# A change to a kernel

A Trainium2 kernel in raw Bass. Each change is traced through the code before it is run; then its result is given, and at the end why.

## The inputs

From the reference program:

~~~python
D_MODEL = 1024
BATCH = 1
SEQ = 256
DEPTH = 2
MLSTM_INNER = 2 * D_MODEL
MLSTM_HEADS = 4
MLSTM_HEAD_DIM = MLSTM_INNER // MLSTM_HEADS
MLSTM_CONV = 4
QKV_BLOCK = 4
MLSTM_CHUNK = 128
S5_GROUP = 16
S5_GROUPS = D_MODEL // S5_GROUP
S5_STATE = 64
S5_CHUNK = 128
DT_MIN = 0.001
DT_MAX = 0.1
D_FF = 2816
N_EXPERTS = 8
TOP_K = 2
N_EVEN = (DEPTH + 1) // 2
N_ODD = DEPTH // 2
DEEPNORM_ALPHA = (2 * DEPTH) ** 0.25
DEEPNORM_BETA = (8 * DEPTH) ** -0.25
LN_EPS = 1e-5
GRID_W = 64
CTX_LEN = 256
N_MIXERS = 3
EPS = 1e-6
ROPE_BASE = 10000.0
Q_BLOCK = 128
N_MOD = 6
MLA_HEADS = 8
MLA_NOPE = 128
MLA_ROPE = 64
MLA_V = 128
MLA_Q_RANK = 384
MLA_KV_RANK = 256
HG_HEADS = 8
HG_DK = D_MODEL // HG_HEADS
HG_DV = D_MODEL // HG_HEADS
HG_CHUNK = 64
DF_HEADS = 8
DF_DQK = D_MODEL // (2 * DF_HEADS)
DF_DV = 2 * DF_DQK
D_FF_2 = -(-(8 * D_MODEL) // (3 * 256)) * 256
N_MLA = (DEPTH + N_MIXERS - 1) // N_MIXERS
N_HG = (DEPTH + N_MIXERS - 2) // N_MIXERS
N_DF = DEPTH // N_MIXERS
def setup_inputs(seed=0):
    out = dict(first_inputs(seed))
    for name, value in second_inputs(seed + 1).items():
        if name != "x":
            out[name + "_2"] = value
    return out
def setup_inputs(seed=0):
    import zlib
    import numpy as np
    out = dict(_drawn_inputs(seed))
    spreads = {}
    factors = {'ada_b': 3.279,
     'ln_mix_g': 2.729,
     'ln_mix_b': 2.83,
     'ln_ffn_g': 2.924,
     'ln_ffn_b': 2.824,
     'mlstm_conv_b': 6.962,
     'mlstm_norm_w': 8.0,
     'mlstm_skip': 8.0,
     's5_lambda_re': 64.0,
     's5_lambda_im': 40.512,
     's5_b_re': 64.0,
     's5_b_im': 64.0,
     's5_c_re': 46.016,
     's5_c_im': 64.0,
     's5_log_dt': 55.424,
     's5_b_glu': 6.132,
     'norm1_w_2': 7.053,
     'norm2_w_2': 6.452,
     'mla_q_norm_w_2': 8.0,
     'mla_kv_norm_w_2': 8.0,
     'mla_qn_w_2': 8.0,
     'mla_qr_w_2': 8.0,
     'mla_kn_w_2': 8.0,
     'mla_kr_w_2': 8.0,
     'hg_o_norm_w_2': 27.082}
    for name, (base, spread) in spreads.items():
        noise = np.random.default_rng([zlib.crc32(name.encode()), seed]).standard_normal(out[name].shape)
        drawn = base * np.exp(spread * noise) if base else spread * noise
        out[name] = jnp.asarray(drawn.astype(out[name].dtype))
    for name, factor in factors.items():
        out[name] = (out[name] * factor).astype(out[name].dtype)
    return out
~~~

## The kernel

This version passes the check below. Parts that the changes do not touch are left out, as marked.

~~~python
from contextlib import ExitStack
import numpy as np
import concourse.bass as bass
from concourse import mybir
P = 128
F32 = mybir.dt.float32
ALU = mybir.AluOpType
ACT = mybir.ActivationFunctionType
AX = mybir.AxisListType
D = 1024
T = 256
DC = D // P
# ... lines 13 to 30 left out
AH = 8
# ... lines 32 to 44 left out
def shape_constants():
    p = np.arange(P)
    parts = {}
    def put(name, a):
        full = np.zeros((P, a.shape[1]), np.float32)
# ... lines 50 to 59 left out
    put("before", np.tile((np.arange(NE)[None] < np.arange(NE)[:, None]).reshape(1, -1), (P, 1)))
# ... lines 61 to 162 left out
def build_program(nc, w, const, out):
    _, cols = shape_constants()
    tile_of, job_of = reserve(TILES), reserve(JOBS)
    with ExitStack() as ctx:
        signals = {}
        def S(name):
            if name not in signals:
                signals[name] = ctx.enter_context(nc.semaphore(name))
            return signals[name]
# ... lines 172 to 196 left out
        ident, ones = c_("ident"), c_("ones")
# ... lines 198 to 206 left out
        def wait_free(pe, j, it=None, per=0):
            if it is not None or j // NB > 0:
                pe.wait_ge(bank_out[j % NB], val(j // NB, it, per // NB))
        def wait_full(eng, j, it=None, per=0):
            eng.wait_ge(bank_full[j % NB], val(j // NB + 1, it, per // NB))
        def full(ins, j):
            ins.then_inc(bank_full[j % NB], 1)
        def out_of(ins, j):
            ins.then_inc(bank_out[j % NB], 1)
        def wait_out(eng, j, it=None, per=0):
            eng.wait_ge(bank_out[j % NB], val(j // NB + 1, it, per // NB))
        def bank(j):
            return psum[:, j % NB, :]
# ... lines 220 to 304 left out
        xtok = zs.rearrange("p c t -> p (c t)")[:, 0:2 * D].rearrange("p (a d) -> p a d", a=2)
# ... lines 306 to 355 left out
        ye = sb("ye", [P, D], work)
# ... lines 357 to 371 left out
        T2 = 2 * T
        a2 = sb("a2", [P, DC, T2], second)
        ctxT = sb("ctxT", [P, DC, T], second)
        norm_gain = sb("norm_gain", [P, DC, 2], second)
        halves = (xT, ctxT)
        work = ExitStack()
        qn = sb("qn", [P, AH, T2], work)
        qr = sb("qr", [P, AH, T2], work)
        kn = sb("kn", [P, AH, T2], work)
        vtok = sb("vtok", [P, 4, D], work)
        cq = sb("cq", [P, 3, T2], work)
        ckv = sb("ckv", [P, 2, T2], work)
        kr = sb("kr", [P, 1, T2], work)
        nstat = sb("nstat", [P, 2, T2], work)
        prob = sb("prob", [P, 2, 3, T2], work)
        smax = sb("smax", [P, 2, 16], work)
        work.close()
        nsq = prob[:, 0]
# ... lines 390 to 396 stand in the diff
        def item_at(kind, h):
            return MLA_ITEMS.index((kind, h, 1))
        def rope_bank(i):
            return psum[:, NB + i % 4, 0:T]
        def turned_rope(i):
            return kr[0:ROPE, 0, 0:T] if i == 0 else qr[0:ROPE, i - 1, 0:T]
# ... lines 403 to 405 left out
        def item_of(m):
            kind, h, n = MLA_ITEMS[m]
            rows = ROPE if kind in ("qr", "kr") else P
            weight = {"cq": "mla_q_norm_w_2", "ckv": "mla_kv_norm_w_2", "kr": "mla_kr_w_2", "qn": "mla_qn_w_2",
                      "qr": "mla_qr_w_2", "kn": "mla_kn_w_2"}[kind]
# ... lines 411 to 413 left out
        hid2 = sb("hid2", [P, FC, T2], work)
# ... lines 415 to 423 left out
        rms_sq_hg = x_rows.rearrange("p r t -> p (r t)").rearrange("p (c t) -> p c t", t=T2)
# ... lines 425 to 451 left out
        lf = sb("lf", [P, 2, AH, T2], work)
        kf = sb("kf", [P, 2, AH, T2], work)
        itok = sb("itok", [P, 4, D], work)
# ... lines 455 to 460 left out
        ek = ctxT
# ... lines 462 to 470 left out
        def att_blocks(g, cross):
            s, t = (1, 0) if cross else (0, 0)
            at = s * AH * T2 + 2 * g * T2 + T + t
            return span(lf, at, [[T2, 2], [(-1 if cross else 1) * AH * T2 + P, 2], [1, P]])
# ... lines 475 to 485 left out
        hid3 = ctxT[:, 0:4].rearrange("p (b a) t -> p b a t", a=2)
        sil3 = ctxT[:, 4:8].rearrange("p (b a) t -> p b a t", a=2)
# ... lines 488 to 492 left out
        out_tok = ework2.rearrange("p k h t -> p (k h t)")[:, 0:2 * D].rearrange("p (a d) -> p a d", a=2)
        block = ctx.enter_context(nc.Block())
        @block.sync
        def _(sp):
            def load(t, width, shape, src, it=None, per=0):
                if it is not None or t >= RING:
                    sp.wait_ge(tile_begun, val(t - RING + 2, it, per))
# ... lines 500 to 502 left out
                sp.dma_start(dst, src).then_inc(loaded[t % RING], 16)
# ... lines 504 to 506 left out
            def load_rows(t, mat, k0, it=None, per=0):
                src = mat[bass.ds(k0, 2 * P)].rearrange("(c p) n -> p c n", p=P)
                load(t, 2 * D, [("p (c n) -> p c n", dict(c=2))], src, it, per)
            def ada(t0, mat, n0, tiles):
                def body(it, j):
                    s = step_of(it, j // 2, 3)
                    load_cols(t0 + j, mat, s * BANK + n0, BANK, k0=4 * (j % 2), kc=4, it=it, per=6)
                for j in range(6):
                    body(None, j)
                if tiles // 6 >= 2:
                    with sp.Fori(1, tiles // 6) as it:
# ... lines 518 to 521 left out
            def ffn(t0, gate, up, down, steps=FSTEPS):
                def pair(t, s, it):
                    e = s // FSTEPS if steps > FSTEPS else 0
                    for i, mat in enumerate((gate, up)):
                        rows = mat[bass.ds(e * D, D)] if steps > FSTEPS else mat
                        load_cols(t + i, rows, (s % FSTEPS) * 256, 256, it=it, per=6)
                pair(t0, 0, None)
                def body(it, j):
                    s = step_of(it, j, 2)
                    t = t0 + 2 + 3 * j
                    pair(t, s + 1, it)
                    load_rows(t + 2, down, s * 256, it=it, per=6)
                repeat(sp, steps - 1, 2, body)
                load_rows(t0 + 3 * steps - 1, down, (steps - 1) * 256)
            def stage_prep():
                sp.wait_ge(S("prow_zero"), 1)
                for dst, src in prow_dmas[0:FIRST_PARAMS]:
                    sp.dma_start(dst, src).then_inc(S("first_params_in"), 16)
            def stage_ada0():
                ada(tile_of["ada_a"], w["ada_w"][0], 0, 8)
            def stage_mlstm():
                t0 = tile_of["m_in"]
                for j in range(16):
                    load_cols(t0 + j, w["mlstm_w_in"][0], 256 * j, 256)
                    if j == 3:
                        for i, name in enumerate(("mlstm_wq", "mlstm_wk", "mlstm_wv")):
                            src = w[name][0].rearrange("(c n) i o -> (n i) c o", n=32)
                            sp.dma_start(qkv_small[:, i], src).then_inc(S("mlstm_small_in"), 16)
                        sp.dma_start(wgates[:], w["mlstm_w_gates"][0].rearrange("(c p) g -> p c g", p=P)
# ... lines 551 to 553 left out
                t0 = tile_of["m_out"]
                for j in range(8):
                    load_cols(t0 + j, w["mlstm_w_out"][0], 256 * (j % 4), 256, k0=8 * (j // 4))
# ... lines 557 to 559 left out
            def stage_s5():
                sp.dma_start(order_[:], const[:, cst.shape[1]:].rearrange("p (i s) -> p i s", i=2)
# ... lines 562 to 564 left out
                t0, glu = tile_of["glu"], w["s5_w_glu"][0]
                for j in range(4):
                    load_cols(t0 + 2 * j, glu, 256 * j, 256)
                    load_cols(t0 + 2 * j + 1, glu, D + 256 * j, 256)
            def stage_moe():
                w13, down = w["moe_w13"][0], w["moe_w2"][0]
                def gate_up_part(t, dst, q, i, g0, n):
                    e, c = chunk_at(q, g0)
                    src = w13[e, 2 * i * P:2 * (i + 1) * P].rearrange("(k p) (u n) -> p k u n", p=P, u=2)
                    for u in range(2):
                        sp.dma_start(dst[:, :, u, g0 * P:(g0 + n) * P], src[:, :, u, c * P:(c + n) * P]
                                     ).then_inc(loaded[t % RING], 16)
                for n, (kind, q, i) in enumerate(EXPERT_TILES):
# ... lines 578 to 581 left out
                        continue
                    sp.wait_ge(tile_begun, t - RING + 2)
                    dst = ring[:, t % RING].rearrange("p (k u n) -> p k u n", k=2, u=2)
                    if two_experts(q):
                        gate_up_part(t, dst, q, i, 0, 2)
# ... lines 587 to 595 stand in the diff
                load_cols(t + 2, mat, 512, 192)
                mat, t = w["mla_w_uq_2"][0], tile_of["mla_uq"]
                for i in range(3):
                    load_cols(t + i, mat, 576 * i, 576 if i < 2 else 384, kc=QR // P)
                mat, t = w["mla_w_ukv_2"][0], tile_of["mla_ukv"]
# ... lines 601 to 604 left out
            def stage_ffn2():
                t0 = tile_of["ffn2"]
                def body(it, j):
                    s = step_of(it, j, 3)
                    load_cols(t0 + 2 * j, w["ffn_w1_2"][0], s * 256, 256, it=it, per=6)
                    load_cols(t0 + 2 * j + 1, w["ffn_w3_2"][0], s * 256, 256, it=it, per=6)
                repeat(sp, FSTEPS, 3, body)
                for i in range(12):
                    k0 = 4 * (i % 6)
                    load_cols(t0 + 22 + i, w["ffn_w2_2"][0], 512 * (i // 6), 512, k0=k0, kc=min(4, FC - k0))
            def stage_hg():
                mat = w["hg_w_in_2"][0]
                for i in range(8):
                    load_cols(tile_of["hg_z"] + i, mat, D + 256 * i, 256)
                for i in range(4):
                    load_cols(tile_of["hg_q"] + i, mat, 256 * i, 256)
                for i in range(4):
                    load_cols(tile_of["hg_i"] + i, mat, 3 * D + 256 * i, 256)
                for i in range(4):
                    load_cols(tile_of["hg_g"] + i, mat, 4 * D + 256 * i, 256)
# ... lines 625 to 628 left out
            def stage_out():
                for g in range(4):
                    c, a = g // 2, g % 2
                    wait_out(sp, job_of["outT"] + g)
                    sp.dma_start(out[0][a * P:(a + 1) * P, c * BANK:(c + 1) * BANK], out_tok[:, a, c * BANK:(c + 1) * BANK]
                                 ).then_inc(S("out_written"), 16)
                sp.wait_ge(S("out_written"), 64)
# ... lines 636 to 647 left out
        def _(pe):
            def mm_pair(t, j, src, kc=DC, start=True, stop_=True, it=None, per_t=0, per_j=0, width=256, before=None):
# ... lines 650 to 661 left out
                full(last, j)
            def stats(j, src, n, width=T, rows=P):
                wait_free(pe, j)
                for k in range(n):
                    last = pe.matmul(bank(j)[0:rows, 0:width], ones[0:rows, 0:rows], src(k), start=k == 0, stop=k == n - 1)
                full(last, j)
            def turn(j, srcs, rows=P):
# ... lines 669 to 673 left out
                full(last, j)
            def ada_step(stage, s, n):
# ... lines 676 to 684 left out
                for k in range(DC):
# ... lines 686 to 688 left out
                    last = pe.matmul(psum[g:g + width, 6, :], held[:, k, at:at + width],
                                     ring[:, (t + k // 4) % RING, (k % 4) * BANK:(k % 4 + 1) * BANK],
                                     start=r == 0 and k < 4, stop=ends and k >= 4, skip_group_check=True)
# ... lines 692 to 702 left out
                last.then_inc(S("mods_full"), 1)
            def token_sums(j, src, n, ready):
                wait_free(pe, j)
                for c in range(DC):
                    ready(c)
# ... lines 708 to 719 stand in the diff
                    last = pe.matmul(bank(j)[:, a * P:(a + 1) * P], inverse_std[:, a:a + 1].broadcast_to([P, P]), ident,
                                     start=True, stop=True)
                full(last, j)
            def layer_norm(i, ready, between=None):
                j = job_of[f"ln{i}"]
                wait_free(pe, j)
                for c in range(DC):
                    if c % 2 == 0:
                        ready(c // 2)
                    last = pe.matmul(bank(j)[:, 0:T], ones, res[:, c], start=c == 0, stop=c == DC - 1)
                full(last, j)
                def squares_ready(c):
                    if c % 2 == 0:
                        pe.wait_ge(S("ln_sq_ready"), 4 * i + c // 2 + 1)
                token_sums(j + 1, lambda c: sqr[:, c], 2, squares_ready)
                if between is not None:
                    between()
                pe.wait_ge(S("ln_inverse_ready"), i + 1)
                spread_inverse(j + 3, 2)
            def ffn(name, steps, ready, before_last=None):
                hid = ffn_bufs[name][0]
                t0 = tile_of[name]
                mm_pair(t0, step_job(name, 0), lambda k: act_in[:, k], before=ready)
                mm_pair(t0 + 1, step_job(name, 0) + 1, lambda k: act_in[:, k])
                def down(t, i, last_step=False):
                    wait_tile(pe, t)
                    wait_out(pe, step_job(name, i) + 1)
                    for n in range(DC):
                        for k in range(2):
                            last = pe.matmul(psum[:, NB + n // 2, (n % 2) * T:(n % 2 + 1) * T],
                                             ring[:, t % RING, k * D + n * P:k * D + (n + 1) * P],
                                             hid[:, i % 2, k], start=i == 0 and k == 0 and n % 2 == 0,
                                             stop=last_step and k == 1,
                                             skip_group_check=True)
# ... lines 754 to 759 left out
                for i in range(steps - 1):
                    t, j = t0 + 2 + 3 * i, step_job(name, i + 1)
# ... lines 762 to 768 left out
                down(t0 + 3 * steps - 1, steps - 1, True)
# ... lines 770 to 784 left out
            def gate_weights():
                pe.wait_ge(S("lanes_ready"), 1)
                pe.wait_ge(S("mlstm_small_in"), 64)
                for o in range(4):
                    j = job_of["m_fold"] + o
                    wait_free(pe, j)
                    full(pe.matmul(bank(j)[:, 0:6 * IC * NH], lanes[:, o], wgates.rearrange("p c g -> p (c g)"),
                                   start=True, stop=True), j)
            def stage_mlstm():
# ... lines 794 to 800 left out
                pe.matmul(psum[:, GATES, 0:T], zeros[:], cst[:, 0:T], start=True, stop=False, skip_group_check=True)
                for c in range(IC):
# ... lines 803 to 807 left out
                    full(last, j)
                    if c % 4 == 3:
                        for src, i in ((xc, 0), (xm, 2)):
                            for k in range(c - 3, c + 1):
                                g = 32 * (k % 4)
                                last = pe.matmul(psum[g:g + 2 * NH, GATES, 0:T], gate_w[:, i // 2, k],
                                                 src[:, k, 4 * (i // 2):4 * (i // 2) + T],
                                                 start=False, stop=c == IC - 1 and i == 2, skip_group_check=True)
# ... lines 816 to 825 left out
                full(last, j)
                for g in range(8):
# ... lines 828 to 833 left out
                    full(last, j)
# ... lines 835 to 842 left out
                full(last, j)
                for h in range(NH):
                    j = job_of["m_rows"] + h
                    wait_free(pe, j)
                    full(pe.matmul(bank(j), ident[0:NH, h:h + 1].broadcast_to([NH, P]),
                                   gate_rows[0:NH, 5:7].rearrange("p a t -> p (a t)"), start=True, stop=True), j)
                def head_mean(h):
                    wait_out(pe, job_of["m_head"] + 4 * h + 3)
                    for k in range(HC):
                        last = pe.matmul(psum[:, MEAN, 0:T], ones, hT[:, h * HC + k], start=k == 0, stop=k == HC - 1)
                    last.then_inc(S("h_mean_full"), 1)
                def head_var(h):
                    pe.wait_ge(S("h_sq_ready"), h + 1)
                    for k in range(HC):
                        last = pe.matmul(psum[:, VAR, 0:T], ones, hsq[:, k], start=k == 0, stop=k == HC - 1)
                    last.then_inc(S("h_var_full"), 1)
                wait_out(pe, job_of["m_qk"] + IC - 1)
                for h in range(NH):
# ... lines 861 to 866 left out
                    full(last, j)
# ... lines 868 to 873 left out
                    for g in range(2):
# ... lines 875 to 880 left out
                        full(last, j + 2 + g)
# ... lines 882 to 886 left out
                for half in range(2):
                    pe.wait_ge(S("h_out_ready"), 2 * half + 2)
                    for g in range(4):
# ... lines 890 to 893 left out
                        for n in range(2):
                            for k in range(8):
                                last = pe.matmul(bank(j)[:, n * T:(n + 1) * T],
                                                 ring[:, t % RING, k * 256 + n * P:k * 256 + (n + 1) * P],
                                                 hT[:, 8 * half + k], start=half == 0 and n == 0 and k == 0,
                                                 stop=half == 1 and k == 7, skip_group_check=True)
                                if n == 0 and k == 0:
                                    last.then_inc(tile_begun, 1)
                        if half == 1:
                            full(last, j)
                        elif g == 1:
                            head_var(NH - 1)
                layer_norm(0, lambda g: wait_out(pe, job_of["m_out"] + g))
            def stage_ffn0():
# ... lines 908 to 918 left out
                layer_norm(1, lambda g: pe.wait_ge(S("ln_sum_ready"), g + 1), lambda: ada_step("c", 0, 2))
                ada_step("c", 1, 2)
            def stage_s5():
# ... lines 922 to 960 left out
                def glu_part(i, k0, k1):
# ... lines 962 to 965 left out
                    for n in range(2):
                        for k in range(k0, k1):
                            if i == 0 and n == 0 or k == DC - 1:
                                pe.wait_ge(S("gelu_ready"), k + 1)
                            last = pe.matmul(bank(j)[:, n * T:(n + 1) * T], ring[:, t % RING, k * 256 + n * P:k * 256 + (n + 1) * P],
                                             gT[:, k], start=n == 0 and k == 0, stop=k == DC - 1, skip_group_check=True)
                            if n == 0 and k == (DC - 1 if i else 0):
                                last.then_inc(tile_begun, 1)
                    if k1 == DC:
                        full(last, j)
# ... lines 976 to 983 left out
                layer_norm(2, lambda g: pe.wait_ge(S("ln_sum_ready"), 4 + g + 1))
            def stage_moe():
# ... lines 986 to 993 left out
                full(last, j)
# ... lines 995 to 1003 left out
                for a, lhs in ((0, ones), (1, earlier)):
                    pe.matmul(bank(j)[:, NE:2 * NE], lhs, chosen[:, a], start=a == 0, stop=a == 1)
                for a in range(2):
                    last = pe.matmul(bank(j)[:, 2 * NE:3 * NE], ones, chosen[:, a], start=a == 0, stop=a == 1)
                full(last, j)
# ... lines 1009 to 1029 left out
                def few_tokens():
                    gather_tokens()
                    def gate_up(t, q, i):
                        wait_tile(pe, t)
                        tile = ring[:, t % RING].rearrange("p (k u n) -> p k u n", k=2, u=2)
                        for r in range(3):
                            for k in range(2):
                                for g in range(4):
                                    at = chunk_at(q, g)[0] * SLOTS + 32 * r
                                    last = pe.matmul(psum[32 * g:32 * g + 32, r, 0:2 * P].rearrange("p (u n) -> p u n", u=2),
                                                     xe[:, 2 * i + k, at:at + 32], tile[:, k, :, g * P:(g + 1) * P],
                                                     start=i == 0 and k == 0, stop=i == 3 and k == 1, skip_group_check=True)
# ... lines 1042 to 1050 left out
                    def down(t, q, i):
                        wait_tile(pe, t)
                        pe.wait_ge(S("moe_hidden_turned"), q + 1)
                        for g in (2 * i, 2 * i + 1):
# ... lines 1055 to 1057 left out
                            for r in range(3):
                                for b in range(4):
                                    a = (g % 2) * D + b * T
                                    last = pe.matmul(psum[32 * b:32 * b + 32, DOWN + r // 2, (r % 2) * T:(r % 2 + 1) * T],
                                                     q_hidT[:, q % 2, r, 32 * g:32 * g + 32], ring[:, t % RING, a:a + T],
                                                     start=c == 0 and r != 1, stop=c == FC - 1, skip_group_check=True)
# ... lines 1064 to 1091 left out
                    for r in range(3):
                        for n in range(2):
                            for b in range(4):
                                rows = slice(32 * b, 32 * b + 32)
                                last = pe.matmul(psum[:, NB + b, n * T:(n + 1) * T], y_quarters[rows, r, n * P:(n + 1) * P],
                                                 last_scatter[rows, r], start=r == 0 and n == 0, stop=r == 2,
                                                 skip_group_check=True)
                    last.then_inc(S("last_spread"), 1)
                def all_tokens():
# ... lines 1101 to 1112 left out
                    for b in range(4):
                        pe.matmul(psum[:, NB + b, :], zeros[:], cst[:, 0:BANK],
                                  start=True, stop=False, skip_group_check=True)
                    for n, (kind, q, i) in enumerate(EXPERT_TILES):
                        t = tile_of["moe"] + n
                        wait_tile(pe, t)
                        if kind == "gate_up":
# ... lines 1120 to 1122 left out
                            for k in range(2):
                                for u in range(2):
                                    for g in range(4):
                                        last = pe.matmul(psum[:, g, u * T:(u + 1) * T], tile[:, k, u, g * P:(g + 1) * P],
                                                         act_in[:, 2 * i + k], start=i == 0 and k == 0 and u == 0,
                                                         stop=i == 3 and k == 1, skip_group_check=True)
# ... lines 1129 to 1132 left out
                        else:
                            pe.wait_ge(S("all_hidden"), q + 1)
                            for k in range(2):
                                for m in range(DC):
                                    last = pe.matmul(psum[:, NB + m // 2, (m % 2) * T:(m % 2 + 1) * T],
                                                     ring[:, t % RING, k * D + m * P:k * D + (m + 1) * P],
                                                     all_hid[:, q % 2, 2 * i + k], start=False, stop=False,
                                                     skip_group_check=True)
# ... lines 1141 to 1145 left out
                with pe.If(is_crowded != 0):
                    all_tokens()
                with pe.Else():
                    few_tokens()
                pe.wait_ge(S("ctx_in"), 16)
# ... lines 1151 to 1157 stand in the diff
                    if before is not None:
                        before(k)
                    at = k * width + col0
                    last = pe.matmul(bank(j)[0:rows], ring[:, t % RING, at:at + rows], src(k), start=k == 0, stop=k == kc - 1)
                    if first and k == 0:
                        last.then_inc(tile_begun, 1)
                full(last, j)
            def rms2(i, src, n=4, between=None):
# ... lines 1166 to 1172 stand in the diff
                spread_inverse(j + 2, n)
            def both_ready(i):
                def wait(k):
                    pe.wait_ge(S("a2_lat_ready"), 8 * i + k + 1)
                    pe.wait_ge(S("a2_ctx_ready"), 8 * i + k + 1)
                return wait
            def stage_mla():
                rms2(0, rms_sq)
                for key in MLA_SEQ:
                    kind, m, c = key
                    if kind == "R":
                        pe.wait_ge(S("item_normed"), (item_at("qr", m - 1) if m else item_at("kr", 0)) + 1)
                        if m >= 5:
                            pe.wait_ge(S("rope_ready"), m - 3)
                        if m == 0:
                            wait_free(pe, mla_job[key])
                            full(pe.matmul(bank(mla_job[key])[0:ROPE, 0:T], c_("rotT")[0:ROPE], turned_rope(m),
# ... lines 1190 to 1195 left out
                    if kind == "V":
# ... lines 1197 to 1202 left out
                        full(last, j)
                        continue
                    name, h, n, rows, dst, weight, slots = item_of(m)
                    if kind == "S":
                        pe.wait_ge(S("nsq_ready"), m + 1)
                        stats(j, lambda k: nsq[0:rows, slots[k]], n, T2, rows)
# ... lines 1209 to 1216 left out
                    elif name in ("qn", "qr"):
# ... lines 1218 to 1222 left out
                        mm_wide(j, t, 192 * (h % 3) + (P if name == "qr" else 0), rows, lambda k: cq[:, k], 3,
# ... lines 1224 to 1232 left out
                for kind, h, k in ATTN_SEQ:
                    if kind == "S":
# ... lines 1235 to 1242 left out
                        spans = [(k * P, 0, T2, 0)] if k < 2 else [(T + a * P, T, T, a * T) for a in range(2)]
                        for q0, k0, n, at in spans:
                            pe.matmul(scores[:, at:at + n], qn[:, h, q0:q0 + P], kn[:, h, k0:k0 + n], start=True, stop=False)
                            last = pe.matmul(scores[:, at:at + n], qr[0:ROPE, h, q0:q0 + P], kr[0:ROPE, 0, k0:k0 + n],
                                             start=False, stop=True)
                        last.then_inc(S("scores_full"), 1)
                    elif kind == "T":
# ... lines 1250 to 1252 left out
                        for s in range(4):
                            last = pe.transpose(psum[:, P_TURNED, s * P:(s + 1) * P], prob[:, h % 2, k, s * P:(s + 1) * P], ident)
                        last.then_inc(S("probT_full"), 1)
                    else:
# ... lines 1257 to 1262 left out
                        for s in range(2):
                            last = pe.matmul(psum[:, HEAD_OUT, T:T2], vtok[:, 2 + s, h * P:(h + 1) * P], probTs[h % 2][:, 4 + s],
# ... lines 1265 to 1272 left out
            def stage_ffn2():
                rms2(1, rms_sq2)
                t0 = tile_of["ffn2"]
                def gate_up(n):
                    wait_tile(pe, t0 + n)
# ... lines 1278 to 1280 left out
                    operands = {1: (quarter[0, 0], lambda k: a2[:, k, 0:T]),
                                2: (quarter[0, 1], lambda k: a2[:, 4 + k, 0:T]),
                                3: (sums[3], lambda k: a2[:, 4 + k, T:T2]),
                                5: (sums[0], lambda k: x_sums[:, 0, k]),
                                6: (sums[1], lambda k: x_sums[:, 1, k]),
                                7: (sums[2], lambda k: a2[:, k, T:T2]),
# ... lines 1287 to 1303 left out
                def down(n):
                    half, kk = divmod(n - N_GATE_UP, 6)
                    wait_tile(pe, t0 + n)
# ... lines 1307 to 1309 left out
                    operands = {1: (quarter[0, 0], lambda g: hid2[:, 2 * g, 0:T]),
                                2: (quarter[0, 1], lambda g: hid2[:, 2 * g + 1, 0:T]),
                                3: (sums[3], lambda g: hid2[:, 2 * g + 1, T:T2]),
                                5: (sums[0], lambda g: hid2[:, 2 * g, T:T2]),
# ... lines 1314 to 1320 left out
                    for at, (q, m) in enumerate(order):
# ... lines 1322 to 1331 left out
                        for k in range(kp):
                            last = pe.matmul(product_bank(q, m), held[:, k, q], moving(2 * kk + k),
                                             start=kk == 0 and k == 0 and m in (1, 5, 3, 6), stop=kk == 5,
                                             skip_group_check=True)
# ... lines 1336 to 1346 left out
            def stage_hg():
# ... lines 1348 to 1443 left out
                for h in range(AH):
# ... lines 1445 to 1448 left out
                    for d in range(2):
                        last = pe.matmul(o, state[:, d, h, T:T + P], (qf, qb)[d][:, h], start=False, stop=d == 1,
                                         skip_group_check=True)
# ... lines 1452 to 1493 left out
        def _(act):
# ... lines 1495 to 1500 left out
            def layer_norm(i):
                for g in range(4):
                    act.wait_ge(S("ln_centred"), 4 * i + g + 1)
                    act.activation(sqr[:, 2 * g:2 * g + 2], res[:, 2 * g:2 * g + 2], ACT.Square).then_inc(S("ln_sq_ready"), 1)
                j = job_of[f"ln{i}"] + 2
                sums_out(j - 1, 2)
                root(j, inverse_std[:, 0:2], bank(j)[:, 0:2], D, ln_eps)
# ... lines 1508 to 1510 left out
            def silu_steps(name, steps, between=None, before_last=None):
# ... lines 1512 to 1520 left out
                if between is not None:
                    between()
# ... lines 1523 to 1537 left out
            def stage_mlstm():
# ... lines 1539 to 1578 left out
                layer_norm(0)
            def head_squares(h):
                act.wait_ge(S("h_centered"), h + 1)
                act.activation(hsq, hT[:, h * HC:(h + 1) * HC], ACT.Square).then_inc(S("h_sq_ready"), 1)
# ... lines 1583 to 1594 left out
            def stage_ffn0():
# ... lines 1596 to 1620 left out
                layer_norm(1)
            def stage_s5():
# ... lines 1623 to 1644 left out
                layer_norm(2)
            def stage_moe():
# ... lines 1647 to 1698 left out
                with act.If(is_crowded != 0):
                    all_tokens()
                with act.Else():
                    few_tokens()
                for g in range(4):
# ... lines 1704 to 1711 stand in the diff
                    for k in halves_in:
                        last = act.activation(dst[:, c, k * T:(k + 1) * T], halves[k][:, c], ACT.Square)
                    last.then_inc(S("rms_sq_ready"), 1)
                j = job_of[f"rms{i}"] + 1
                sums_out(j - 1, n)
                root(j, inverse_std[:, 0:n], bank(j)[:, 0:n], D, rms_eps)
            def rms2_ctx(i, m, shift):
                for c in range(DC):
                    act.wait_ge(S("a2_ctx_scaled"), 4 * i + c // 2 + 1)
                    act.activation(a2[:, c, T:T2], a2[:, c, T:T2], ACT.Identity, bias=mod[:, m, shift + c, 1:2],
                                   scale=norm_gain[:, c, 1:2]).then_inc(S("a2_ctx_ready"), 1)
            def stage_mla():
                rms2(0, rms_sq, lambda c: act.wait_ge(S("x2_ready"), c // 2 + 1), (0,))
# ... lines 1725 to 1732 left out
                for kind, m, c in MLA_SEQ:
# ... lines 1734 to 1739 left out
                    elif kind == "P":
# ... lines 1741 to 1747 left out
                        out_of(act.activation(nsq[0:rows, slots[c]], bank(j)[0:rows], ACT.Square), j)
# ... lines 1749 to 1752 left out
                for kind, h, k in ATTN_SEQ:
                    if kind == "S":
                        act.wait_ge(S("max_ready"), 3 * h + k + 1)
                        for a in range(1 if k < 2 else 2):
                            n = T2 if k < 2 else T
                            at = 2 * k + a
                            last = act.activation(prob[:, h % 2, k, a * n:(a + 1) * n], score_bank(h, k)[:, a * n:(a + 1) * n],
# ... lines 1760 to 1794 left out
            def stage_hg():
# ... lines 1796 to 1848 left out
                for i in range(4):
                    act.wait_ge(S("o_full"), i + 1)
                    act.activation(ework[:, 0, 2 * i:2 * i + 2], psum[:, NB + i].rearrange("p (h t) -> p h t", h=2), ACT.Square
# ... lines 1852 to 1873 left out
        def _(dve):
# ... lines 1875 to 1898 left out
            def layer_norm(i, l, which, signal):
                j = job_of[f"ln{i}"]
                wait_full(dve, j)
                mean = bank(j)[:, None, 0:T].broadcast_to([P, 2, T])
                for g in range(4):
                    pair = res[:, 2 * g:2 * g + 2]
                    dve.scalar_tensor_tensor(pair, mean, -1.0 / D, pair, ALU.mult, ALU.add).then_inc(S("ln_centred"), 1)
                out_of(dve.drain(), j)
                wait_out(dve, j + 2)
                dve.reciprocal(inverse_std[:, 0:2], inverse_std[:, 0:2]).then_inc(S("ln_inverse_ready"), 1)
                wait_full(dve, j + 3)
                rstd = bank(j + 3)[:, None, 0:T].broadcast_to([P, 2, T])
                for g in range(4):
                    pair = res[:, 2 * g:2 * g + 2]
                    last = dve.tensor_tensor(pair, pair, rstd, ALU.mult)
                    if g == 3:
                        out_of(last, j + 3)
                    dve.drain()
                    for c in range(2 * g, 2 * g + 2):
                        if signal is None:
                            last = dve.tensor_scalar(xT[:, c], res[:, c], col(f"ln_{which}_g{l}", c),
                                                     col(f"ln_{which}_b{l}", c), ALU.mult, ALU.add)
                        else:
                            dve.tensor_scalar(act_in[:, c], res[:, c], ln_affine[:, 0, c:c + 1], ln_affine[:, 1, c:c + 1],
                                              ALU.mult, ALU.add).then_inc(S(signal), 1)
                    if signal is None:
                        last.then_inc(S("x2_ready"), 1)
                if signal is not None and i != 1:
                    for c in range(DC):
                        dve.tensor_scalar(xT[:, c], res[:, c], ln_affine[:, 2, c:c + 1], ln_affine[:, 3, c:c + 1],
                                          ALU.mult, ALU.add)
                dve.drain()
# ... lines 1931 to 1946 left out
            def ffn_residual(m, name=None):
                for c in range(DC):
# ... lines 1949 to 1952 left out
                    if c % 2:
                        last.then_inc(S("ln_sum_ready"), 1)
# ... lines 1955 to 2106 left out
            def s5_parameters():
                dt, th, lam, mag, kk, sn, hs, den, ar, ai, kr, ki, cs, t1 = (sv[:, i] for i in range(14))
# ... lines 2109 to 2136 left out
                step(t1, li, li, ALU.mult)
                step(den, den, t1, ALU.add)
# ... lines 2139 to 2141 left out
                step(t1, ai, li, ALU.mult)
                step(kr, kr, t1, ALU.add)
                step(kr, kr, den, ALU.mult)
                step(ki, ai, lr, ALU.mult)
                step(t1, ar, li, ALU.mult)
                step(ki, ki, t1, ALU.subtract)
                step(ki, ki, den, ALU.mult)
                dve.nop().then_inc(S("s5_params_ready"), 1)
            def stage_ffn0():
# ... lines 2151 to 2157 left out
                layer_norm(1, 0, "ffn", "s5_u_ready")
            def stage_s5():
# ... lines 2160 to 2211 left out
                for i in range(4):
# ... lines 2213 to 2224 left out
                    last.then_inc(S("ln_sum_ready"), 1)
                layer_norm(2, 1, "mix", "moe_in_ready")
            def stage_moe():
# ... lines 2228 to 2274 left out
                def few_tokens():
# ... lines 2276 to 2286 left out
                    for q in range(QUADS):
# ... lines 2288 to 2291 left out
                        for e in ended_by(q - 2):
                            add(e)
                        if q == QUADS - 3:
                            dve.drain()
                            for c in range(DC):
# ... lines 2297 to 2303 stand in the diff
                        if c % 2:
                            last.then_inc(S("ln_sum_ready"), 1)
                def all_tokens():
                    dve.wait_ge(S("gateT_full"), 1)
                    dve.tensor_copy(gate8[0:NE], psum[0:NE, 0, 0:T]).then_inc(S("gate8_ready"), 1)
# ... lines 2309 to 2312 left out
                    dve.drain()
                    for q in range(QUADS):
                        dve.wait_ge(S("all_silu"), q + 1)
                        for g in range(4):
                            dve.tensor_tensor(all_sil[:, g], all_sil[:, g], gate_bc[:, chunk_at(q, g)[0]], ALU.mult)
                        dve.drain()
# ... lines 2319 to 2325 stand in the diff
                    all_tokens()
                with dve.Else():
                    few_tokens()
                layer_norm(3, 1, "ffn", None)
            def rms2(i, m, norm, shift, dst):
                gain = col(norm, 0, DC)[:, :, None].broadcast_to([P, DC, 2])
# ... lines 2332 to 2349 left out
            def stage_mla():
                rms2(0, 2, "norm1_w_20", 0, [a2[:, :, 0:T], a2[:, :, T:T2]])
# ... lines 2352 to 2379 left out
                def scale_rows(n):
# ... lines 2381 to 2386 left out
                    pr = prob[:, h % 2, k].rearrange("p (g s) -> p g s", g=g)
# ... lines 2388 to 2404 left out
            def stage_ffn2():
                rms2(1, 2, "norm2_w_20", 24, [a2[:, :, 0:T], a2[:, :, T:T2]])
                dve.wait_ge(S("a2_ctx_ready"), 12)
                dve.drain()
                x11, x12, x21, x22 = a2[:, 0:4, 0:T], a2[:, 0:4, T:T2], a2[:, 4:8, 0:T], a2[:, 4:8, T:T2]
# ... lines 2410 to 2434 left out
                def down_quads(half, q):
                    full, c, dst = 8 * half + 4 * q, 4 * half + 2 * q, quads[:, q]
# ... lines 2437 to 2442 left out
                    dve.wait_ge(S("down_full"), full + 2)
# ... lines 2444 to 2446 left out
                    dve.wait_ge(S("down_full"), full + 3)
# ... lines 2448 to 2452 left out
                    dve.wait_ge(S("down_full"), full + 4)
# ... lines 2454 to 2463 left out
            def stage_hg():
                rms2(2, 3, "norm1_w_21", 0, [a2[:, :, 0:T], a2[:, :, T:T2]])
                x11, x12, x21, x22 = a2[:, 0:4, 0:T], a2[:, 0:4, T:T2], a2[:, 4:8, 0:T], a2[:, 4:8, T:T2]
                t1, t2, t3, t4 = (z_x_sums[:, n] for n in range(4))
                dve.wait_ge(S("a2_ctx_ready"), 20)
                dve.drain()
                dve.tensor_tensor(t1, x12, x11, ALU.subtract).then_inc(S("x_sums_ready"), 1)
                dve.drain()
                dve.wait_ge(S("a2_ctx_ready"), 24)
                dve.tensor_tensor(t2, x22, t1, ALU.subtract).then_inc(S("x_sums_ready"), 1)
# ... lines 2474 to 2502 left out
                def past_products(d):
                    dve.drain().then_inc(S("forget_ready"), 1)
                    for h in range(AH):
                        x = lf[:, d, h, T:T2] if d else lf[:, d, h, T2 - 1:T - 1:-1]
# ... lines 2507 to 2787 left out
~~~

## The check

Each version is built for the chip and then run in the instruction-level simulator with its race detector on. The run must end, and the outputs must be finite and agree with the reference within bounds. A version can fail by a data race, a semaphore race, a deadlock, NaN or inf, wrong values, a read of memory that it has not written, or a refusal by the build. The simulator fills memory that was never written with NaN and refuses most reads of bytes that still belong to an earlier tile.

## Change 1, to the kernel above

~~~diff
--- before.py
+++ after.py
@@ -390,7 +390,7 @@
         rms_sq = qn
         probTs = [x.rearrange("p a t -> p (a t)")[:, 0:6 * T].rearrange("p (s t) -> p s t", t=T) for x in (cq, act_in)]
         oT = a2
-        ctx_tok = qr.rearrange("p h t -> p (h t)")[:, 0:2 * D].rearrange("p (a d) -> p a d", a=2)
+        ctx_tok = prob.rearrange("p i k t -> p (i k t)")[:, 0:2 * D].rearrange("p (a d) -> p a d", a=2)
         rope_tmp = prob[:, 1]
         mla_buf = {"cq": cq, "ckv": ckv, "kr": kr, "qn": qn, "qr": qr, "kn": kn}
         mla_job = {key: job_of["mla_seq"] + n for n, key in enumerate(key for key in MLA_SEQ if key[0] != "R" or key[1] == 0)}
@@ -587,9 +587,8 @@
                         gate_up_part(t, dst, q, i, 2, 2)
                     else:
                         gate_up_part(t, dst, q, i, 0, 4)
+                sp.dma_start(ctx_tok, w["ctx_2"][0].rearrange("(a p) d -> p a d", p=P)).then_inc(S("ctx_in"), 16)
             def stage_mla():
-                sp.wait_ge(S("experts_done"), 1)
-                sp.dma_start(ctx_tok, w["ctx_2"][0].rearrange("(a p) d -> p a d", p=P)).then_inc(S("ctx_in"), 16)
                 mat, t = w["mla_w_in_2"][0], tile_of["mla_in"]
                 load_cols(t, mat, 0, 256)
                 load_cols(t + 1, mat, 256, 256)
@@ -708,12 +707,20 @@
                     g = 32 * (c % 4)
                     last = pe.matmul(bank(j)[g:g + 32, 0:n * P], ones[:, 0:32], src(c), start=c < 4, stop=c >= 4)
                 full(last, j)
+                columns_of_sums(j, n)
+            def columns_of_sums(j, n):
                 wait_free(pe, j + 1)
                 wait_out(pe, j)
                 for a in range(n):
                     last = pe.matmul(bank(j + 1)[:, a:a + 1], part_sums[:, a * P:(a + 1) * P], c_("pick")[:, 0:1],
                                      start=True, stop=True)
                 full(last, j + 1)
+            def half_sums(j, src, t0, t1):
+                for c in range(DC):
+                    g = 32 * (c % 4)
+                    last = pe.matmul(bank(j)[g:g + 32, t0:t1], ones[:, 0:32], src(c), start=c < 4, stop=c >= 4,
+                                     skip_group_check=True)
+                return last
             def spread_inverse(j, n):
                 wait_free(pe, j)
                 for a in range(n):
@@ -1151,7 +1158,11 @@
                 for g in range(4):
                     turn(job_of["ctxT"] + g, [ctx_tok[:, a, (2 * g + d) * P:(2 * g + d + 1) * P]
                                               for d in range(2) for a in range(2)])
-                layer_norm(3, lambda g: pe.wait_ge(S("ln_sum_ready"), 8 + g + 1))
+                def context_sums():
+                    wait_free(pe, job_of["rms0"])
+                    pe.wait_ge(S("ctx_sq_ready"), 1)
+                    half_sums(job_of["rms0"], lambda c: rms_sq[:, c, T:T2], T, T2)
+                layer_norm(3, lambda g: pe.wait_ge(S("ln_sum_ready"), 8 + g + 1), between=context_sums)
             def mm_wide(j, t, col0, rows, src, kc, width, first, before=None):
                 wait_free(pe, j)
                 for k in range(kc):
@@ -1166,7 +1177,16 @@
                 j = job_of[f"rms{i}"]
                 def squares_ready(c):
                     pe.wait_ge(S("rms_sq_ready"), 8 * i + c + 1)
-                token_sums(j, lambda c: src[:, c], n, squares_ready)
+                if i:
+                    token_sums(j, lambda c: src[:, c], n, squares_ready)
+                else:
+                    for c in range(DC):
+                        squares_ready(c)
+                        g = 32 * (c % 4)
+                        last = pe.matmul(bank(j)[g:g + 32, 0:T], ones[:, 0:32], src[:, c, 0:T], start=c < 4, stop=c >= 4,
+                                         skip_group_check=True)
+                    full(last, j)
+                    columns_of_sums(j, n)
                 if between is not None:
                     between()
                 pe.wait_ge(S("rms_inverse_ready"), i + 1)
@@ -1704,8 +1724,9 @@
                     j = job_of["ctxT"] + g
                     wait_full(act, j)
                     out_of(act.activation(ctxT[:, 2 * g:2 * g + 2], bank(j).rearrange("p (a t) -> p a t", a=2), ACT.Copy), j)
+                wait_out(act, job_of["ctxT"] + 3)
+                act.activation(rms_sq[:, :, T:T2], ctxT[:], ACT.Square).then_inc(S("ctx_sq_ready"), 1)
                 layer_norm(3)
-                act.activation(rms_sq[:, :, T:T2], ctxT[:], ACT.Square)
             def rms2(i, dst, ready, halves_in, n=4):
                 for c in range(DC):
                     ready(c)
@@ -2297,7 +2318,6 @@
                                 dve.scalar_tensor_tensor(res[:, c], res[:, c], mod1[:, 1, 40 + c, 0:1], xT[:, c],
                                                          ALU.mult, ALU.add)
                     dve.wait_ge(S("last_spread"), 1)
-                    dve.drain().then_inc(S("experts_done"), 1)
                     for c in range(DC):
                         last = dve.scalar_tensor_tensor(res[:, c], psum[:, NB + c // 2, (c % 2) * T:(c % 2 + 1) * T],
                                                         mod1[:, 1, 40 + c, 0:1], res[:, c], ALU.mult, ALU.add)
@@ -2319,7 +2339,6 @@
                         dve.tensor_tensor(all_hid[:, q % 2], all_sil, psum[:, 0:4, T:2 * T], ALU.mult
                                           ).then_inc(S("all_hidden"), 1)
                     dve.wait_ge(S("all_summed"), 1)
-                    dve.drain().then_inc(S("experts_done"), 1)
                     ffn_residual(1)
                 is_crowded = dve.value_load(crowded[0:1, 0:1], min_val=0, max_val=1)
                 with dve.If(is_crowded != 0):
~~~

### Trace

1. Hunks in order.
- `ctx_tok` moves from `qr` to the first 2048 floats of each partition of `prob`.
- SP: the context load moves to the end of `stage_moe`; the wait on `experts_done` goes.
- PE: `token_sums` is split into itself and `columns_of_sums`; `half_sums` is new.
- PE, end of `stage_moe`: `layer_norm(3)` gets `between=context_sums`, which writes columns T:T2 of bank(`rms0`) after a wait on `ctx_sq_ready`.
- PE `rms2`: for i = 0, only columns 0:T are summed, with no `wait_free`.
- ACT: the Square of `ctxT` into `rms_sq[:, :, T:T2]` (`rms_sq` is `qn`) moves before `layer_norm(3)`, behind `wait_out(act, ctxT+3)`, and signals.
- DVE: both `experts_done` drains go.

2. Bounds of `ctx_tok`. `prob` is [P, 2, 3, 512], which is 3072 floats; the view takes 2048 as [P, 2, 1024]. The rearrange names match the four dimensions, and the view fits.

3. Does the early DMA overwrite live MoE data? Within `work`, qn, qr, kn and vtok take 16384 bytes each (65536); cq 6144, ckv 4096, kr 2048 and nstat 4096 bring the start of `prob` to 81920. The context takes bytes 81920 to 90112 beyond the base of that stack, and `second` (a2 16384, ctxT 8192, norm_gain 64) was allocated before it. The old place, `qr`, began at 16384. The MoE buffers are declared in lines left out. Visible uses suggest xe at 8 chunks of some hundreds of slots, `ye` 4096, `all_hid` 8192, `all_sil` 4096 and `gate_bc` 8192, which total less than 80 KiB. Overlap is not shown, but the unseen layout prevents a proof.

4. Earlier owners of those bytes. The DMA follows the SP wait `tile_begun, t - RING + 2` for the last expert tiles, so PE is deep in the MoE and S5 is over. Later owners: `nsq = prob[:, 0]` and `rope_tmp = prob[:, 1]` are written in the MLA stage. ACT reaches `nsq` only after `wait_full` on the ctxT jobs, whose PE transposes read `ctx_tok`. DVE reaches `rope_tmp` through later PE products.

5. Do PE reads of `ctx_tok` wait? `pe.wait_ge(S("ctx_in"), 16)` stands before the turns; one DMA adds 16 to that semaphore, and the Trainium skill's DMA page says the full 16 means all data landed.

6. What did `experts_done` protect besides the DMA? It delayed the ctxT turns, the ACT writes to `ctxT`, and the MLA weight loads.
- The weight loads use ring slots, each guarded by `sp.wait_ge(tile_begun, val(t - RING + 2, ...))`.
- The turns use banks j % NB, which gate_up also uses directly (0 to 2, or 0 to 3 in `all_tokens`). PE reaches the turns after its last down and spread. Those need the hidden values (`all_hidden`, `moe_hidden_turned`), and these need the reads of the gate_up banks finished.
- DVE's remaining residual reads take `psum[:, NB + c // 2, ...]`, so banks NB and up; the turns do not enter them.

7. Could ACT's earlier write to `qn` hit bytes that DVE or PE still reads? The Square comes after all four ctxT banks are filled, so PE's earlier expert matmuls have completed; the TensorE page states that matmuls complete in program order. After `last_spread`, DVE reads PSUM, `mod1` and `res`; `all_tokens` ends in `ffn_residual(1)`. The expert operands were consumed before that. `sqr` is now written after the context squares rather than before. It serves every layer norm across different work stacks, and its definition is left out; no printed line places it in `qn`.

8. ACT reading its own copies. `wait_out(act, job_of["ctxT"] + 3)` waits for the last of four copies. The PSUM page calls ScalarE a strict FIFO, which alone speaks of the queue; PE already relies on the same form, `wait_out(pe, job_of["m_qk"] + IC - 1)`, for a run of jobs. All four copies are one stream on one engine and the last one's completion is waited on. The input is SBUF [P, 8, 256] and the output is strided SBUF, both legal.

9. Bank of `rms0`. ln3 holds jobs j to j+3; `bank(j)` with the direct banks NB to NB+3 points to NB = 4. If `rms0` is j+4, it shares the bank of job j, and `wait_free` needs DVE's `out_of(dve.drain(), j)`, which follows the centring. The squares already waited on depend on that centring, so PE does not block. JOBS is not printed; a gap of three jobs would wait on j+3, filled only later, but nothing suggests one.

10. Flags. In `half_sums`, c = 0..3 start in quadrants 0, 32, 64 and 96; c = 4..7 accumulate there. In `rms2(0)`, c = 0..3 start again on 0:T. The PSUM page says `first_mm` clears bits over the whole bank in those quadrants, not data. Columns T:T2 are complete by then and never accumulated again, so their values survive. c = 4..7 add onto 0:T where bits were just set.

11. Does anything use the bank between the two halves? PE next does `spread_inverse(j + 3, 2)`, another bank. `full(last, j)` fires once, after the second half, and ACT's `sums_out(j - 1, n)` follows it. The one increment per job is kept, and `columns_of_sums(j, n)` with n = 4 matches.

12. Deadlock across engines. ACT copies ctxT, squares, then waits for `ln_centred`. PE gives the turns, then the ln3 sums, then waits for `ctx_sq_ready`, which ACT signals before its norm. For centring DVE depends on PE's ln3 sums, but not on `ctx_sq_ready`. The order is acyclic. `rms_sq_ready` counts 1 to 8 for i = 0 as before, from `halves_in = (0,)`.

13. No fault follows from the printed lines. The riskiest access is the context DMA into `prob` while experts run; its offset of 81920 or more is what keeps it apart, without a printed closing line. Next is the split accumulation, closed by `first_mm` leaving data intact. The forecast is that the version passes, with residual risk of a data race.

Verdict before the run: it passes the check (chance of passing: 73 in 100).

### Result

The version passed the check. It also gave the right result on a Trainium2 chip.

## Why change 1 passed

A near version failed with a data race:

~~~text
RaceCondition: Single-core race (core 0)
READ(ctxT) without proper synchronization with prior op WRITE(ctxT) which is Activation instruction #493, but this READ is only synchronized with Activation instructions through #492.
Prior Instruction I-20183 : ACT Activation wait:S[bank_full3]>=42 out=[dt.float32@ctxT_set:[[2048, 128], [1, 512]]] in=[dt.float32@psum_set+1536:[[4096, 128], [1, 512]], 0, 1, 0] func=ActivationFunctionType.Copy  update:S[bank_out3]++1
Current Instruction I-20190 : ACT Activation out=[dt.float32@qn_set+256:[[4096, 128], [512, 8], [1, 256]]] in=[dt.float32@ctxT_set:[[2048, 128], [1, 2048]], 0, 1, 0] func=ActivationFunctionType.Square  update:S[ctx_sq_ready]++1
~~~

From that version to this one:

~~~diff
--- before.py
+++ after.py
@@ -1725,4 +1725,5 @@
                     wait_full(act, j)
                     out_of(act.activation(ctxT[:, 2 * g:2 * g + 2], bank(j).rearrange("p (a t) -> p a t", a=2), ACT.Copy), j)
+                wait_out(act, job_of["ctxT"] + 3)
                 act.activation(rms_sq[:, :, T:T2], ctxT[:], ACT.Square).then_inc(S("ctx_sq_ready"), 1)
                 layer_norm(3)
~~~

The place most likely to break is the new same-engine read on ACT. Four `ACT.Copy` activations write `ctxT`, two chunks each, and the moved Square then reads all of `ctxT[:]`. Each copy increments a bank semaphore through `out_of`, but issue order on ACT does not by itself make the copies' writes visible to the Square. The added `wait_out(act, job_of["ctxT"] + 3)` waits for the last copy's increment, and so for its write and those of the three copies before it on ACT.

The near version lacks exactly that line, and the message names the pair: I-20183, the Copy writing `ctxT` with `update:S[bank_out3]++1`, and I-20190, the Square reading `ctxT` with no wait of its own. It adds that the read is synchronized only through Activation #492, one short of #493. That Copy writes `ctxT` from offset 0, so it is the first of the four, g = 0, on bank 3; with four rotating banks the last copy is on bank 2, and the added line waits on that bank's semaphore. The message counts ACT's instructions in order, so a wait on the last copy also covers #493.

Before the change, the Square came after `layer_norm(3)`. Its waits on `ln_centred` sit behind PE's turns and sums and DVE's work; likely its later waits covered the copies. Moving the Square up removed that cover. The rule comes from the message; the Trainium skill's Bass-independent evidence is on VectorE, where a same-engine read after write without a semaphore was measured stale, and for a ScalarE accumulator output used as the next `scale`.

The trace in hindsight. The forecast was right. Step 8 decided it: it found the `wait_out` on the last of four copies and closed the read with that wait. Step 9 says "a gap of three jobs would wait on j+3, filled only later"; the tested `rms0` bank has no printed job number, so this rested on a guess, as did "If `rms0` is j+4". Steps 3 and 7 rested on left-out lines: the MoE layout and the definition of `sqr`. The pass settles, for the simulated run, the doubts of steps 3, 7 and 9. Step 3's sum holds: 65536 + 6144 + 4096 + 2048 + 4096 = 81920. Step 10's claim that clearing bits leaves data intact matches the PSUM page.

To carry over. When a read is moved up to sit directly behind writes of the same buffer on the same ScalarE queue, check for a wait on the last write's completion semaphore between them; other waits that used to stand in between may have been the only cover.
